# A change to a kernel

A Trainium2 kernel in raw Bass. Each change is traced through the code before it is run; then its result is given, and at the end why.

## The inputs

From the reference program:

~~~python
D_MODEL = 1024
BATCH = 1
SEQ = 128
DEPTH = 2
DEC_BATCH = 1
DEC_SEQ = 256
PAST_LEN = 128
GRID_W = 64
HEAD_DIM = 64
A_HEADS = 4
A_KV = 2
WINDOW = 128
B_HEADS = 4
B_KV = 2
Q_BLOCK = 128
ROPE_THETA = 10000.0
ROPE_QUARTER = HEAD_DIM // 4
SSM_HEADS = 8
SSM_HEAD_DIM = 64
D_SSM = SSM_HEADS * SSM_HEAD_DIM
SSM_GROUPS = 2
SSM_STATE = 64
CONV_W = 3
CHUNK = 128
XBC_DIM = D_SSM + 2 * SSM_GROUPS * SSM_STATE
D_MIX = A_HEADS * HEAD_DIM + B_HEADS * HEAD_DIM + D_SSM
IN_SIZES = (A_HEADS * HEAD_DIM, A_KV * HEAD_DIM, A_KV * HEAD_DIM,
            B_HEADS * HEAD_DIM, B_KV * HEAD_DIM, B_KV * HEAD_DIM,
            D_SSM, XBC_DIM, 2 * SSM_HEADS)
D_IN = (A_HEADS + 2 * A_KV + B_HEADS + 2 * B_KV) * HEAD_DIM + D_SSM + XBC_DIM + 2 * SSM_HEADS
N_EGROUPS = 4
EXPERTS_PER_GROUP = 4
N_EXPERTS = N_EGROUPS * EXPERTS_PER_GROUP
TOP_K_IN_GROUP = 2
D_EXPERT = 256
EPS = 1e-6
kernel_name = 'hymba_prefix_diffusion_step'
f32 = jnp.float32
~~~

The reference program's inputs, by name, type and shape:

~~~text
x_prompt: float32 [1, 128, 1024]
x_sample: float32 [1, 256, 1024]
cache_a_k: float32 [1, 2, 128, 2, 64]
cache_a_v: float32 [1, 2, 128, 2, 64]
cache_b_k: float32 [1, 2, 128, 2, 64]
cache_b_v: float32 [1, 2, 128, 2, 64]
state_ssm_fwd: float32 [1, 2, 8, 64, 64]
state_ssm_bwd: float32 [1, 2, 8, 64, 64]
c: float32 [1, 1024]
c_ctx: float32 [1024]
norm1_g: float32 [2, 1024]
norm2_g: float32 [2, 1024]
final_norm_g: float32 [1024]
w_ada: float32 [2, 1024, 6144]
b_ada: float32 [2, 6144]
w_in: float32 [2, 1024, 2320]
a_sink: float32 [2, 4]
q_norm_g: float32 [2, 64]
k_norm_g: float32 [2, 64]
conv_w: float32 [2, 3, 768]
conv_b: float32 [2, 768]
dt_bias: float32 [2, 2, 8]
a_log: float32 [2, 2, 8]
d_skip: float32 [2, 8]
ssm_norm_g: float32 [2, 512]
w_out: float32 [2, 1024, 1024]
w_router_group: float32 [2, 1024, 4]
b_router_group: float32 [2, 4]
w_router_expert: float32 [2, 1024, 16]
b_router_expert: float32 [2, 16]
w_gate: float32 [2, 16, 1024, 256]
w_up: float32 [2, 16, 1024, 256]
w_down: float32 [2, 16, 256, 1024]
~~~

## The kernel

This version passes the check below. Parts that the changes do not touch are left out, as marked.

~~~python
from contextlib import ExitStack
import numpy as np
import concourse.bass as bass
from concourse import mybir
from concourse.alu_op_type import AluOpType as ALU
ACT = mybir.ActivationFunctionType
F32 = mybir.dt.float32
F32R = mybir.dt.float32r
BF16 = mybir.dt.bfloat16
I32 = mybir.dt.int32
AX = mybir.AxisListType
P = 128
DEPTH, D, SEQ, DEC = 2, 1024, 128, 256
KD = D // P
TILES = (SEQ + DEC) // P
TOK = TILES * P
HD = 64
NH, NKV = 4, 2
SH, SG, DS = 8, 2, 512
XBC, DT = 768, 16
DT_PAD = 32
D_IN = 2320
OFF_B, OFF_Z, OFF_XBC, OFF_DT = 512, 1024, 1536, 2304
# ... lines 24 to 28 left out
PIECE = 2048
# ... lines 30 to 41 left out
R_N1, R_N2, R_BADA, R_CW, R_CB, R_SG = 0, 8, 16, 64, 82, 88
N_PROW = 92
T_DTB, T_AL, T_DSK, T_SINK, T_BG, T_BE, T_GQK = 0, 16, 32, 40, 44, 48, 64
# ... lines 45 to 48 left out
R_PICK = R_EIGHT + DT
N_PCOL = R_PICK + 2 * (NG + NE)
# ... lines 51 to 68 left out
    key = np.arange(DEC)[None, :]
# ... lines 70 to 101 left out
        for name, at in (("dt_bias", T_DTB), ("a_log", T_AL), ("d_skip", T_DSK), ("a_sink", T_SINK),
                         ("b_router_group", T_BG), ("b_router_expert", T_BE)):
# ... lines 104 to 119 left out
PAIRS = len(HEADS) // 2
# ... lines 121 to 139 left out
UNITS = [u for e in range(NE + 1) for u in
         ([("gua", e), ("gub", e)] if e < NE else []) + ([("down", e - 1)] if e else [])]
# ... lines 142 to 150 left out
def moe_steps(p):
# ... lines 152 to 160 left out
    for e in range(NE + 1):
        if e < NE:
            s.append(("gua", p, e))
        if e:
            s.append(("turn_hid", p, e - 1))
        if e == NE:
            s.append(("scatter_ahead", p))
        if e < NE:
            s += behind("gua", e) + [("gub", p, e), ("hid", p, e)] + behind("gub", e)
        if e:
            s += [("down", p, e - 1)] + behind("down", e - 1)
# ... lines 172 to 179 stand in the diff
    s += [("rows", 0, m) for m in range(TILES)] + [("rows", 1, m) for m in range(TILES)]
    def rows(g, m):
        return [("rows", 2 * g, m), ("rows", 2 * g + 1, m)]
    s += [("ssm_in", 0)] + rows(1, 0) + [("seg", 0), ("rest", 1), ("prep", 0)] + rows(1, 1)
    s += [("ssm_y", 0), ("ssm_in", 1), ("seg", 1), ("w_split", 4), ("rest", 2), ("prep", 1)] + rows(1, 2) + [("turn_qk", 0)]
    s += [("ssm_y", 1), ("ssm_in", 2), ("w_split", 5), ("rows", 4, 0), ("seg", 2), ("rows", 4, 1), ("rows", 4, 2), ("turn_qk", 1), ("prep", 2)]
    s += [("rows", 5, m) for m in range(TILES)] + [("ssm_y", 2), ("silu_z",)]
    burst = 6 if l else 3
    s += ada[early:burst]
    heads = head_steps()
    at = heads.index(("scores", 2))
    heads[at:at] = [("ssm_off", 1)]
    at = heads.index(("scores", 3))
    heads[at:at] = [("ssm_off", 2)]
    at = heads.index(("scale", PAIRS - 1)) + 1
# ... lines 195 to 201 stand in the diff
        want = min(len(rest), len(rest) * (i + 1) * 3 // (len(heads) * 2)) if i < len(heads) // 3 else \
            len(rest) // 2 + (len(rest) - len(rest) // 2) * (i + 1 - len(heads) // 3) // (len(heads) - len(heads) // 3)
        s += rest[done:want]
# ... lines 205 to 213 stand in the diff
    if l == DEPTH - 1:
        experts = [x for x in experts if x not in (("split_hi", 0, 0), ("split_lo", 0, 0))]
    else:
        for part in ("split_hi", "split_lo"):
            experts.remove((part, 0, 1))
# ... lines 219 to 227 stand in the diff
        experts[at + 2:at + 2] = [("x_low", 0), ("x_high", 1)]
    return s + experts + [("more",)]
def build(nc, a, a_out):
    PASSES = TILES
    pieces = []
    late = set()
    more_pieces = []
    STEPS = [layer_steps(l) for l in range(DEPTH)]
    for l in range(DEPTH):
        first_late = None
        for s in STEPS[l]:
            if s == ("scores", 0):
                first_late = len(pieces)
            if s[0] == "xbc":
                if l == 0:
                    pieces.append(("first", 0, 0))
                for i in range(2 if l in ROUNDED else 0, KD // 2):
                    pieces.append(("xbc", l, i))
                    if l == 0:
                        pieces += [("first", 0, j) for j in (2 * i + 1, 2 * i + 2) if j < KD]
                pieces += [("win", l, p) for p in range(5)] + [("w_hi", l, 2), ("win", l, 5), ("w_hi", l, 4), ("h_hi", l, 0),
                                                               ("h_hi", l, 1), ("w_hi", l, 5)]
            elif s[0] == "ada":
                if s[2:] == (1, 0) and l in ROUNDED:
                    pieces += [("xbc", l, 0), ("xbc", l, 1)]
                pieces.append(s)
# ... lines 254 to 260 stand in the diff
    for s in more_steps():
        if s[0] in ("gua", "gub", "down"):
            more_pieces.append(s)
    held_by = {}
    for l in range(DEPTH):
        held_by.update({("win", l, 4): ("xbc", l, 3), ("win", l, 5): ("win", l, 0), ("w_hi", l, 2): ("xbc", l, 2),
                        ("w_hi", l, 4): ("win", l, 1), ("w_hi", l, 5): ("xbc", l, 2),
                        ("h_hi", l, 0): ("xbc", l, 0), ("h_hi", l, 1): ("xbc", l, 1)})
    for l in ROUNDED:
        held_by.update({("win", l, 0): ("ada", l, 1, 0), ("win", l, 1): ("ada", l, 1, 1),
# ... lines 271 to 273 left out
        return key[0] in ("w_hi", "h_hi")
# ... lines 275 to 279 left out
    for n, key in enumerate(pieces):
        if key in late:
            layer = 0 if n < pieces.index(("xbc", 1, 0)) else 1
# ... lines 283 to 289 left out
        if key in held_by:
# ... lines 291 to 293 left out
        elif key in [("ada", x, 1, k) for x in ROUNDED for k in (2, 3)]:
# ... lines 295 to 304 left out
        for n, key in enumerate(more_pieces):
            key = (key[0], l, *key[1:])
            place[key], in_slot[key] = more_slots[n % len(more_slots)], n // len(more_slots) + 1
    with ExitStack() as ctx:
        def sb(name, shape, dt=F32, c=ctx):
            return c.enter_context(nc.sbuf_tensor(name, shape, dt))[:]
# ... lines 311 to 336 left out
        pcol = sb("pcol", [P, N_PCOL])
# ... lines 338 to 344 left out
        silu_c = sb("silu_c", [P, KD, 32])
        ada_rows = sb("ada_rows", [P, 512])
        mods = sb("mods", [P, DEPTH, 48, 2])
# ... lines 348 to 447 left out
        psum = ctx.enter_context(nc.psum_tensor("psum", [P, 8, 512], F32))[:]
# ... lines 449 to 489 left out
        def fill(key, b=None):
# ... lines 491 to 503 left out
        def bank(key):
            return psum[:, uses[key][0], :]
# ... lines 506 to 509 left out
        def was_read(key):
            return read_sem(key), 1
# ... lines 512 to 545 left out
        def wx(name, l, i):
            return sig[name], per[name] * ROUNDED.index(l) + i + 1
        def hx(name, l, c):
            return sig[name], per[name] * ROUNDED.index(l) + c + 1
# ... lines 550 to 558 left out
        def gathered(eng, copy, l, p, t, i):
            key = ("xg", l, p, t, i)
            eng.wait_ge(*full(key))
            copy(xg[i][:, :, t, :], bank(key).rearrange("p (g s) -> p g s", g=NG)).then_inc(*was_read(key))
        for l in range(DEPTH):
            for n in range(4):
                release["wout", l, n] = (sig["mlo"], per["mlo"] * l + n + 1)
# ... lines 566 to 572 left out
        def _(pe):
            ident = c_("ident")
            def ada(l, t, k):
                key = ("ada", l, t)
                pe.wait_ge(*landed(("ada", l, t, k)))
                w = slot(("ada", l, t, k))
# ... lines 579 to 589 stand in the diff
                    last.then_inc(*used(("ada", l, t, k)))
# ... lines 591 to 597 stand in the diff
                pe.wait_ge(*fill(key, b))
                for i in range(n):
                    last = pe.matmul(bank(key), ident_b, mask_b.rearrange("p b k -> p (b k)"), start=True, stop=True,
                                     skip_group_check=True)
                    if i == n - 2:
                        last.then_inc(*filled(key))
# ... lines 604 to 614 left out
            def unread(n):
                for _ in range(n):
                    pe.matmul(psum[:, 0, 0:P], ones, ones, start=True, stop=True, skip_group_check=True)
# ... lines 618 to 674 left out
            def router(l, c):
# ... lines 676 to 685 left out
            def moe(l, kind, arg):
# ... lines 687 to 711 left out
                elif kind == "gather":
# ... lines 713 to 715 left out
                    for n in range(KD * arg[1], KD * (arg[1] + 1)):
# ... lines 717 to 720 left out
                        for m in range(TILES):
# ... lines 722 to 726 left out
                            elif first_use:
                                pe.wait_ge(*taken(("hrow", l, m, half)))
# ... lines 729 to 815 left out
            for l in range(DEPTH):
                for step in STEPS[l]:
# ... lines 818 to 829 left out
                    elif kind == "xbc":
# ... lines 831 to 833 left out
                        for i in range(KD // 2):
# ... lines 835 to 839 left out
                            for kk in range(2):
# ... lines 841 to 854 left out
                                if k % 4 == 3:
                                    for q in range(4):
                                        at = k - 3 + q
# ... lines 858 to 928 left out
                    elif kind == "turn_qk":
# ... lines 930 to 933 left out
                        for t in range(2):
                            pe.wait_ge(*fill(("qkT", l, m, t)))
                            dst = bank(("qkT", l, m, t))
                            for i in range(3):
                                at = t * OFF_B + i * P
# ... lines 939 to 1025 left out
                    elif kind == "scores":
# ... lines 1027 to 1045 left out
                        if m:
                            for kv in range(NKV):
                                last = pe.matmul(dsts[kv][:, DEC:TOK], qkT[half[kv], 3 * t + i, m * P:(m + 1) * P],
                                                 ckT[half[kv], l, t, :], start=False, stop=True,
                                                 skip_group_check=True)
# ... lines 1051 to 1067 left out
                    elif kind == "values":
# ... lines 1069 to 1072 left out
                        pe.wait_ge(*fill(("values", l, b)))
                        dst = bank(("values", l, b))
                        chunks = 1 if m == 0 else 3
                        for c in range(chunks):
                            for kv in range(NKV):
                                at = t * OFF_B + 384 + kv * HD
# ... lines 1079 to 1083 left out
                        last.then_inc(*filled(("values", l, b)))
# ... lines 1085 to 1092 left out
                    elif kind == "wout":
                        for n, (half, part) in enumerate(OUT_UNITS):
# ... lines 1095 to 1103 left out
                            for c in range(4 * half, 4 * half + 4):
                                cols = slice((c % 4) * P, (c % 4 + 1) * P)
                                if part:
                                    pe.wait_ge(*fill(("wout", l, c), (0, 1, 2, 3, 4, 0, 1, 5)[c]))
                                dst = bank(("wout", l, c))
                                for k in range(4):
                                    for i, (w, x) in enumerate(((hi, a_hi), (hi, a_lo), (lo, a_hi))):
                                        last = pe.matmul(dst[:, 0:TOK], w[:, k, cols], x[:, k, :],
                                                         start=(part == 1 and k == 0 and i == 0),
                                                         stop=(part == 0 and k == 3 and i == 2))
                                if not part:
                                    last.then_inc(*filled(("wout", l, c)))
                                if n == 0 and c == 0:
# ... lines 1117 to 1122 stand in the diff
                                    router(l, 4)
                            if part:
                                last.then_inc(out_spent, 1)
                    elif kind == "router":
                        router(l, arg[0])
                    elif kind == "hrow":
                        m, half = arg
                        pe.wait_ge(sig["scaled"], per["scaled"] * l + (2 * KD if half else 6))
                        pe.wait_ge(*fill(("hrow", l, m, half), ((2, 3, 4), (1, 5, 6))[half][m]))
                        dst = bank(("hrow", l, m, half))
                        for j in range(4):
                            pe.matmul(dst[:, j * P:(j + 1) * P], aT[:, 4 * half + j, m * P:(m + 1) * P], ident, start=(j == 0),
                                      stop=False, is_transpose=True, skip_group_check=True)
                    elif kind == "hshift":
# ... lines 1137 to 1139 left out
                        pe.matmul(bank(("hrow", l, m, half)), std_r[0:96, m * P:(m + 1) * P],
                                  blk[0:96, 1 if m else 0, 4 * half:4 * half + 4, :].rearrange("p c n -> p (c n)"), start=False,
                                  stop=True, skip_group_check=True).then_inc(*filled(("hrow", l, m, half)))
                    elif kind == "token":
                        pe.wait_ge(sig["roots"], per["roots"] * l + 1)
                        pe.wait_ge(*fill(("token", l), 0))
                        dst = bank(("token", l))
                        for m in range(TILES):
                            last = pe.matmul(dst[:, m:m + 1], root[0:1, 1, m * P:(m + 1) * P], ones[0:1, 0:1], start=True,
                                             stop=True, skip_group_check=True)
                        last.then_inc(*filled(("token", l)))
                    elif kind == "logits":
                        n = NG + NE
                        pe.wait_ge(*taken(("logitsT", l)))
                        pe.wait_ge(*fill(("logits", l), 0))
                        dst = bank(("logits", l))
                        for m in range(TILES):
                            at = R_PICK + (n if m else 0)
                            last = pe.matmul(dst[:, m * n:(m + 1) * n], lgT[:, m * P:(m + 1) * P], pcol[:, at:at + n], start=True,
                                             stop=True, skip_group_check=True)
                        last.then_inc(*filled(("logits", l)))
                    elif kind == "rank":
# ... lines 1162 to 1169 left out
                        for m in range(1, TILES):
                            pe.matmul(dst[:, m * NG:every], ones, goh[:, 0:every - m * NG], start=False,
                                      stop=(m == TILES - 1), skip_group_check=True)
                        last = pe.matmul(dst[:, every:2 * every], ones, goh, start=True, stop=True, skip_group_check=True)
# ... lines 1174 to 1198 left out
        def _(sp):
            sp.dma_start(pcol, a["pcol"]).then_inc(pcol_in, 16)
            for two in range(KD // 2):
                sp.dma_start(xT[:, 2 * two:2 * two + 2, :], a["xT"][:, 2 * two:2 * two + 2, :]).then_inc(x_in[two], 16)
            def load(key):
                dst = slot(key)
                kind, l, at = key[0], key[1], key[2:]
                if kind == "first":
# ... lines 1207 to 1213 stand in the diff
                    src = a["w_rows"][l, at[0]]
                elif kind == "wout":
                    src = a["w_out"][l, OUT_UNITS[at[0]][0], OUT_UNITS[at[0]][1]]
                elif kind == "down":
                    src = a["w_down"][l, at[1]].rearrange("(f p) n -> p f n", p=P)
                    dst = dst.rearrange("p (f n) -> p f n", f=2)
                else:
                    src = a["w_gu"][l, at[1], 0 if kind == "gua" else 1]
                if key == ("first", 0, 0):
                    half = PIECE // 2
                    sp.dma_start(dst[:, 0:half], src[:, 0:half]).then_inc(first_in, 16)
                    dst, src = dst[:, half:PIECE], src[:, half:PIECE]
# ... lines 1226 to 1234 left out
            behind_rows = [pieces[pieces.index(("w_hi", l, 5)) + 1] for l in range(DEPTH)]
            until_experts = pieces[0:pieces.index(("gua", 0, 0, 0))]
            for n, key in enumerate(pieces):
# ... lines 1238 to 1257 left out
                last_unit = pieces.index(("down", l, 0, NE - 1))
                sp.wait_ge(sig["flag"], l + 1)
                over = sp.value_load(flag[0:1, l:l + 1], min_val=0, max_val=1)
                with sp.If(over != 0):
                    for former in pieces[last_unit - (RING - HELD) + 1:last_unit + 1]:
# ... lines 1263 to 1274 left out
            sp.wait_ge(out_sem, 6 * 16 * DEPTH)
        @block.scalar
        def _(act):
            act.preload_act_table_set("natural_log_exp_and_others")
            act.wait_ge(pcol_in, 16)
            act.activation(small[:, 0:16], pcol[:, 2 * N_PROW + 8:2 * N_PROW + 24], ACT.Exp, scale=-1.0)\
                .then_inc(setup_act, 1)
# ... lines 1282 to 1289 stand in the diff
                    for former in held[l].values():
                        act.wait_ge(*release[former])
                elif n == 1:
                    act.wait_ge(*full(("turn", l, len(HEADS) - 1)))
                elif n == 2:
                    act.wait_ge(out_spent, 2 * l + 1)
                else:
                    act.wait_ge(*full(("wout", l, 3)))
                act.copy(splits[out_split(n)][:, 0, :], slot(("wout", l, n))).then_inc(sig["mhi"], 1)
            def split_win(l, p):
# ... lines 1300 to 1304 left out
                act.copy(win_hi(l, p), slot(("win", l, p))).then_inc(sig["in_hi"], 1)
            def x_split(l, i):
                act.wait_ge(*landed(("xbc", l, i)))
                if i == 2:
                    act.wait_ge(sig["wx_spent"], ROUNDED.index(l) + 1)
                elif i == 3:
                    act.wait_ge(*release["xbc", l, 1])
                act.copy(wx_hi[:, i % 2, :, :], x_of(l, i)).then_inc(sig["wx_hi"], 1)
# ... lines 1313 to 1318 left out
            def weighted(c):
                act.activation(hT[:, c, :], xT[:, c, :], ACT.Copy, scale=pcol[:, 2 * N_PROW + c:2 * N_PROW + c + 1])
            def squares(l, n, chunks=range(KD)):
# ... lines 1322 to 1324 left out
                for c in chunks:
                    if l or n:
                        act.wait_ge(*taken(("wout", l, c) if n else ("sc", l - 1, 0, c)))
# ... lines 1328 to 1341 left out
            def x_high(l, c):
                if c >= 2:
                    act.wait_ge(sig["routed"], per["routed"] * l + c - 1)
                act.copy(x_hi[:, c % 2, :], xT[:, c, :]).then_inc(sig["scaled"], 1)
            def row_norm(l):
                key = ("ss", l, 1)
                act.wait_ge(*full(key))
                act.activation(root[:, 0, :], bank(key)[:, 0:TOK], ACT.Ln, bias=eps_col, scale=1.0 / D).then_inc(*was_read(key))
# ... lines 1350 to 1352 left out
            def norm(l, n):
# ... lines 1354 to 1356 left out
                act.activation(src[:, 0:TOK], src[:, 0:TOK], ACT.Ln, bias=eps_col, scale=1.0 / D).then_inc(act_step, 1)
# ... lines 1358 to 1366 left out
                for c in range(KD):
                    act.wait_ge(sig["hx"], per["hx"] * (l - 1) + (1, 2, 3, 3, 4, 4, 4, 4)[c])
                    for j, part in ((0, slice(0, P)), (1, slice(P, TOK))):
                        ins = act.activation(hT_hi[:, c, part], hT[:, c, part], ACT.Identity, scale=amul[:, l, 0, c, j:j + 1],
                                             bias=mods[:, l, SH1 + c, j:j + 1])
                    ins.then_inc(sig["hx_hi"], 1)
                x_split(l, 2)
            def moe(l, kind, arg):
                if kind == "weights":
# ... lines 1376 to 1380 left out
                    act.copy(cwT, bank(key)[0:2 * EPG, :]).then_inc(*was_read(key))
                    if p:
                        moe(l, "selT", (p,))
                elif kind == "selT":
                    p = arg[0]
                    for g in range(NG):
# ... lines 1387 to 1389 left out
                        act.copy(selT[:, g, :], src[:, 0:TOK]).then_inc(*was_read(key))
# ... lines 1391 to 1401 left out
                elif kind == "split_hi":
# ... lines 1403 to 1411 left out
                    elif n == 1:
                        act.wait_ge(*full(("wout", l, KD - 1)))
                    else:
                        act.wait_ge(*full(("ss", l, 1)))
                    act.copy(splits[unit_split(n)][:, 0, :], slot(key)).then_inc(raised("whi", l, p), 1)
                elif kind == "turn_hid":
# ... lines 1418 to 1421 left out
                    act.copy(hidT[:, e % 2, :], src[:, 0:2 * P]).then_inc(raised("hthi", l, p), 1)
                elif kind == "down":
                    p, e = arg
                    if e % EPG == EPG - 1:
                        g = e // EPG
                        for half in range(2):
                            act.wait_ge(*full(("yg", l, p, g, half)))
                            src = bank(("yg", l, p, g, half))
                            act.copy(y_hi[:, g, half * 512:(half + 1) * 512], src).then_inc(raised("yhi", l, p), 1)
# ... lines 1431 to 1433 left out
            for l in range(DEPTH):
                for step in STEPS[l]:
                    kind, arg = step[0], step[1:]
                    if kind == "norm":
# ... lines 1438 to 1448 left out
                        else:
                            norm(l, 0)
                        if not (l or arg[0]):
                            for j in range(KD):
                                key = ("first", 0, j)
                                act.wait_ge(*full(key))
                                act.copy(ada_rows[:, 0:2 * P], bank(key)[:, 0:2 * P]).then_inc(*was_read(key))
# ... lines 1456 to 1462 stand in the diff
                    elif kind == "w_split":
                        if l or arg[0] > 1:
                            split_win(l, arg[0])
                        if l in ROUNDED and arg[0] == 0:
                            x_split(l, 3)
                    elif kind == "h_split" and l in ROUNDED:
                        continue
                    elif kind == "h_split":
# ... lines 1471 to 1476 left out
                        act.copy(hT_hi[:, part, :], hT[:, part, :]).then_inc(sig["in_hi"], 1)
                    elif kind == "xbc":
# ... lines 1479 to 1481 left out
                        def middle_tap(c):
                            key = ("xbc", l, c)
                            act.wait_ge(*full(key))
                            cw = pcol[:, l * N_PROW + R_CW + 6 + c:l * N_PROW + R_CW + 6 + c + 1]
                            cb = pcol[:, l * N_PROW + R_CB + c:l * N_PROW + R_CB + c + 1]
                            act.activation(xbc[:, c, :], bank(key)[:, 0:TOK], ACT.Identity, scale=cw, bias=cb).then_inc(sig["conv"], 1)
# ... lines 1488 to 1493 left out
                        act.activation(dtw[:, 2, :], dtw[:, 1, :], ACT.Ln, bias=one_col).then_inc(sig["dt_r"], 1)
# ... lines 1495 to 1508 left out
                    elif kind == "rows":
# ... lines 1510 to 1516 left out
                        if g == 2:
                            act.copy(z[:, m, :], src).then_inc(*was_read(key))
# ... lines 1519 to 1521 left out
                        act.copy(row[:, m, g * 512 + 256:(g + 1) * 512], src[:, 256:512]).then_inc(*was_read(key))
                    elif kind == "prep":
                        m = arg[0]
                        act.wait_ge(sig["bss"], per["bss"] * l + m + 1)
                        act.activation(nrm[:, 8:14], nrm[:, 0:6], ACT.Ln, bias=eps_col, scale=1.0 / HD).then_inc(act_step, 1)
                        act.wait_ge(act_step, act_steps())
                        act.activation(nrm[:, 16:22], nrm[:, 8:14], ACT.Exp, scale=-0.5).then_inc(sig["brs"], 1)
                    elif kind == "turn_qk":
                        m = arg[0]
                        for t in range(2):
# ... lines 1532 to 1534 left out
                            act.copy(qkT[:, 3 * t:3 * t + 3, m * P:(m + 1) * P], src).then_inc(*was_read(key))
                    elif kind == "ssm_in":
# ... lines 1537 to 1543 left out
                        act.copy(xs, src).then_inc(*was_read(key))
# ... lines 1545 to 1552 left out
                        for h in range(SH):
                            ins = act.activation(cbw[:, h, :], c_("incl_f"), ACT.Identity, scale=dtd[:, m, h:h + 1],
                                                 bias=dts[:, m, SH + h:SH + h + 1])
# ... lines 1556 to 1562 left out
                    elif kind == "ssm_y":
                        if arg[0] == 0:
# ... lines 1565 to 1567 left out
                            act.copy(stout.rearrange("p a b n -> p (a b n)"), src).then_inc(*was_read(key))
# ... lines 1569 to 1589 left out
                    elif kind == "turn":
                        v = arg[0]
                        for u in (2 * v, 2 * v + 1):
# ... lines 1593 to 1597 left out
                            if b >= 2:
                                act.wait_ge(*full(("values", l, b - 2)))
                            act.copy(pT[:, b % 2, kv, 0:chunks, i, :],
                                     src[:, 0:chunks * P].rearrange("p (c k) -> p c k", k=P)).then_inc(*was_read(key))
                    elif kind == "gate_norm":
# ... lines 1603 to 1607 left out
                        act.activation(nrm[:, 27:30], nrm[:, 24:27], ACT.Ln, bias=eps_col, scale=1.0 / DS).then_inc(act_step, 1)
# ... lines 1609 to 1617 left out
                    elif kind == "o_split":
                        for b in range(len(BLOCKS)):
                            act.wait_ge(*taken(("values", l, b)))
                        act.copy(o_hi, oT).then_inc(sig["ohi"], 1)
# ... lines 1622 to 1627 left out
                    elif kind == "token":
                        key = ("token", l)
                        act.wait_ge(*full(key))
                        act.copy(rtok, bank(key)[:, 0:TILES]).then_inc(*was_read(key))
# ... lines 1632 to 1634 left out
                    elif kind == "h_hi":
                        m, half = arg
                        act.wait_ge(*full(("hrow", l, m, half)))
                        src = bank(("hrow", l, m, half)).rearrange("p (t s) -> p t s", t=4)
                        act.wait_ge(*taken(("token", l)))
# ... lines 1640 to 1651 left out
            norm(DEPTH, 0)
# ... lines 1653 to 1667 left out
        def _(dve):
# ... lines 1669 to 1672 left out
            dve.memset(silu_c, 0.0).then_inc(dve_step, 1)
            dve.wait_ge(dve_step, dve_steps())
            dve.wait_ge(setup_act, 1)
            ts(small[:, 0:16], small[:, 0:16], 1.0, None, ALU.add).then_inc(dve_step, 1)
            dve.wait_ge(dve_step, dve_steps())
            dve.reciprocal(small[:, 16:32], small[:, 0:16]).then_inc(dve_step, 1)
            dve.wait_ge(dve_step, dve_steps())
            tt(silu_c[:, :, 0:2].rearrange("p k j -> p j k"), pcol[:, 2 * N_PROW + 8:2 * N_PROW + 24].rearrange("p (j k) -> p j k", j=2),
               small[:, 16:32].rearrange("p (j k) -> p j k", j=2), ALU.mult).then_inc(siluc_ready, 1)
# ... lines 1682 to 1693 stand in the diff
                    stt(amul[:, l, n, :, :], mods[:, l, sc:sc + KD, :], 1.0,
                             gain.unsqueeze(2).to_broadcast((P, KD, 2)), ALU.add, ALU.mult).then_inc(dve_step, 1)
                    dve.wait_ge(dve_step, dve_steps())
            def fold(c, squared, base):
                dve.wait_ge(squared, base + c + 1)
                ins = tt(sq[:, 0, :], sq[:, 0, :], sq[:, c, :], ALU.add)
# ... lines 1700 to 1704 left out
            for c in range(FIRST_FOLD + 1, KD):
                dve.wait_ge(sig["sq"], c + 1)
                ins = tt(sq[:, FIRST_FOLD, :], sq[:, FIRST_FOLD, :], sq[:, c, :], ALU.add)
# ... lines 1708 to 1712 left out
            def first(j):
# ... lines 1714 to 1716 left out
                bias = pcol[:, R_BADA:R_BADA + 2 * KD].rearrange("p (i c) -> p c i", i=2)[:, j, :]
                mod = mods[:, 0, 0:2 * KD, :].rearrange("p (i c) j -> p c i j", i=2)[:, j, :, :]
                tt(mod, src, bias.unsqueeze(2).to_broadcast((P, 2, 2)), ALU.add).then_inc(*was_read(key))
                dve.wait_ge(*taken(key))
                ts(amul[:, 0, 0, j, :], mods[:, 0, SC1 + j, :], 1.0, pcol[:, R_N1 + j:R_N1 + j + 1], ALU.add, ALU.mult)\
                    .then_inc(dve_step, 1)
                dve.wait_ge(dve_step, dve_steps())
            def norm(l, n):
# ... lines 1725 to 1784 left out
                dve.tensor_copy(sides[:, 0, :], c_("after"))
                dve.tensor_copy(sides[:, 1, :], c_("before"))
# ... lines 1787 to 1791 left out
            def out_lo(l, n):
                dve.wait_ge(sig["mhi"], per["mhi"] * l + n + 1)
                hi, lo = splits[out_split(n)][:, 0, :], splits[out_split(n)][:, 1, :]
                tt(lo, slot(("wout", l, n)), hi.bitcast(F32), ALU.subtract).then_inc(sig["mlo"], 1)
# ... lines 1796 to 1818 left out
            def shift_parts(l):
# ... lines 1820 to 1823 left out
                bias = tab[:, l, T_BG:T_BG + n]
# ... lines 1825 to 1846 left out
            def first_of(out, eq, scratch, mi):
                iota4 = c_("iota", 4).unsqueeze(1).to_broadcast((P, TILES, 4))
                stt(scratch, eq, -100.0, iota4, ALU.mult, ALU.add).then_inc(dve_step, 1)
# ... lines 1850 to 1853 left out
            def select(l, p, slots):
                for m in range(TILES):
                    tt(sel[:, m, :, :], c_("iota").unsqueeze(1).to_broadcast((P, NG, P)),
                       slots[:, m, :].unsqueeze(2).to_broadcast((P, NG, P)), ALU.is_equal).then_inc(raised("sel", l, p), 1)
# ... lines 1858 to 1906 left out
            for l in range(DEPTH):
                for step in STEPS[l]:
# ... lines 1909 to 1930 left out
                    elif kind == "xbc":
# ... lines 1932 to 1934 left out
                        def side_taps(c):
# ... lines 1936 to 1946 left out
                            stt(xbc[:, c, P:TOK - 1], src[:, P + 1:TOK], cw[2], xbc[:, c, P:TOK - 1],
                                              ALU.mult, ALU.add).then_inc(*was_read(key))
# ... lines 1949 to 1952 left out
                        bias = tab[:, l, T_DTB:T_DTB + DT].unsqueeze(1).to_broadcast((P, TILES, DT))
                        tt(dtw[:, 0, :].rearrange("p (m n) -> p m n", n=DT),
                                         src[:, TOK:TOK + TILES * DT].rearrange("p (m n) -> p m n", n=DT), bias, ALU.add).then_inc(*was_read(key))
# ... lines 1956 to 1960 left out
                        ts(dtw[:, 4, :], dtw[:, 1, :], 1.0, None, ALU.add).then_inc(dve_step, 1)
# ... lines 1962 to 1972 left out
                        tt(dtw[:, 3, :], dtw[:, 3, :], dtw[:, 2, :], ALU.add).then_inc(dve_step, 1)
                        dve.wait_ge(dve_step, dve_steps())
                        stt(dts.rearrange("p m n -> p (m n)"), dtw[:, 0, :], 0.0, dtw[:, 3, :], ALU.max, ALU.add).then_inc(dve_step, 1)
# ... lines 1976 to 1989 left out
                    elif kind == "prep":
# ... lines 1991 to 1997 left out
                        dve.tensor_reduce(nrm[:, 0:6], tmp[:, 2, 0:6 * HD].rearrange("p (h d) -> p h d", d=HD),
                                                        AX.X, ALU.add).then_inc(sig["bss"], 1)
# ... lines 2000 to 2003 left out
                        tt(b6h, b6h, nrm[:, 16:22].unsqueeze(2).to_broadcast((P, 6, HD)), ALU.mult).then_inc(dve_step, 1)
# ... lines 2005 to 2047 left out
                    elif kind == "ssm_y":
# ... lines 2049 to 2053 left out
                        tt(y[:, m, :], src, yx, ALU.add).then_inc(*was_read(key))
                        if m:
# ... lines 2056 to 2068 left out
                            tt(hin[:, d, :], src[:, 0:256], hin[:, d, :], ALU.add).then_inc(*was_read(key))
                    elif kind == "ssm_off":
                        m = arg[0]
                        dve.wait_ge(*taken(("ydiag", l, m)))
                        for g in range(2):
# ... lines 2074 to 2077 left out
                            tt(tmp[:, g, :].rearrange("p (d h n) -> p d h n", d=2, h=4), src,
                                             dec.unsqueeze(3).to_broadcast((P, 2, 4, HD)), ALU.mult).then_inc(*was_read(key))
# ... lines 2080 to 2082 left out
                        for d in range(2):
                            tt(ym, ym, tmp[:, 0:2, d * 256:(d + 1) * 256], ALU.add).then_inc(dve_step, 1)
# ... lines 2085 to 2103 left out
                    elif kind == "scale":
# ... lines 2105 to 2111 left out
                        if t == 0:
                            dve.wait_ge(sig["es"], per["es"] * l + sum(1 for x in range(v + 1) if HEADS[2 * x][1] == 0))
                            tt(att[:, 4, two], den, att[:, 3, two], ALU.add).then_inc(dve_step, 1)
# ... lines 2115 to 2155 left out
                    elif kind == "wout":
# ... lines 2157 to 2175 left out
                        dve.tensor_reduce(shift_sum, shift_wr, AX.X, ALU.add).then_inc(sig["shift_wr"], 1)
# ... lines 2177 to 2197 left out
                    elif kind == "logits":
# ... lines 2199 to 2202 left out
                        dve.wait_ge(*taken(("token", l)))
# ... lines 2204 to 2216 left out
                    elif kind == "combine":
# ... lines 2218 to 2221 left out
                        tt(e16.rearrange("p m (g j) -> p m g j", g=NG),
                                lg[:, :, NG:n].rearrange("p m (g j) -> p m g j", g=NG),
                                rt[:, 0, :, :].unsqueeze(3).to_broadcast((P, TILES, NG, EPG)), ALU.mult).then_inc(dve_step, 1)
                        dve.wait_ge(dve_step, dve_steps())
                        dve.tensor_reduce(rt[:, 10, :, :], e16.rearrange("p m (g j) -> p m j g", g=NG), AX.X, ALU.add).then_inc(dve_step, 1)
# ... lines 2227 to 2233 left out
                        stt(rt[:, 12, :, :], rt[:, 11, :, :], -BIG, rt[:, 10, :, :], ALU.mult, ALU.add).then_inc(dve_step, 1)
# ... lines 2235 to 2243 left out
                        dve.tensor_reduce(col(13, 2), rt[:, 2, :, :], AX.X, ALU.add).then_inc(dve_step, 1)
                        dve.wait_ge(dve_step, dve_steps())
                        dve.wait_ge(sig["shares"], per["shares"] * l + 2)
                        stt(col(15, 0), col(3, 0), 1.0, col(13, 2), ALU.add, ALU.mult).then_inc(dve_step, 1)
# ... lines 2248 to 2255 left out
                        tt(rt[:, 1, :, :], rt[:, 16, :, :], rt[:, 17, :, :], ALU.add).then_inc(dve_step, 1)
# ... lines 2257 to 2269 left out
                    elif kind == "h_lo":
# ... lines 2271 to 2275 left out
                        dve.wait_ge(*taken(("token", l)))
                        stt(h_lo[:, m, part, :], bank(key).rearrange("p (t s) -> p t s", t=4), rtok[:, m:m + 1],
                            h_hi[:, m, part, :].bitcast(F32), ALU.mult, ALU.subtract).then_inc(*was_read(key))
                    elif kind == "rank":
# ... lines 2280 to 2283 left out
                        stt(rt[:, 4, :, :], src[:, 0:every].rearrange("p (m g) -> p m g", g=NG), 1.0, rt[:, 0, :, :],
                            ALU.add, ALU.mult).then_inc(dve_step, 1)
                        dve.wait_ge(dve_step, dve_steps())
                        select(l, 0, rt[:, 4, :, :])
                        dve.tensor_reduce(rt[:, 5, 0, :], src[:, every:2 * every].rearrange("p (m g) -> p g m", g=NG),
                                          AX.X, ALU.add).then_inc(*was_read(key))
                    elif kind == "more":
                        dve.wait_ge(sig["flag"], l + 1)
                        over = dve.value_load(flag[0:1, l:l + 1], min_val=0, max_val=1)
                        with dve.If(over != 0):
# ... lines 2294 to 2296 left out
                            for c in range(1, KD - 2):
                                if c > 1:
                                    dve.wait_ge(more_sig[l]["fold"], c - 1)
                                tt(sq[:, 0, :], sq[:, 0, :], sq[:, c, :], ALU.add).then_inc(more_sig[l]["fold"], 1)
# ... lines 2301 to 2304 left out
        def _(pool):
# ... lines 2306 to 2308 left out
            for l in range(DEPTH):
                for step in STEPS[l]:
# ... lines 2311 to 2329 left out
                    tt(yx.rearrange("p (h n) -> p h n", h=SH), xh,
                                    skip[:, m, :].unsqueeze(2).to_broadcast((P, SH, HD)), ALU.mult).then_inc(sig["yx"], 1)
# ... lines 2332 to 2370 left out
~~~

## The check

Each version is built for the chip and then run in the instruction-level simulator with its race detector on. The run must end, and the outputs must be finite and agree with the reference within bounds. A version can fail by a data race, a semaphore race, a deadlock, NaN or inf, wrong values, a read of memory that it has not written, or a refusal by the build. The simulator fills memory that was never written with NaN and refuses most reads of bytes that still belong to an earlier tile.

## Change 1, to the kernel above

~~~diff
--- before.py
+++ after.py
@@ -172,8 +172,11 @@
     return s + [("scatter", p)]
 def more_steps():
     return [s for p in range(1, TILES) for s in moe_steps(p)]
+def last_piece(t):
+    return KD - 1 if t < 2 else KD // 2 - 1
+IN_WOUT = ({(2, KD - 2): 0, (2, KD - 1): 1, (3, 4): 2, (3, 5): 3}, {(2, KD - 2): 0})
 def layer_steps(l):
-    ada = [("ada", l, t, k) for t in (1, 2) for k in range(KD)]
+    ada = [("ada", l, t, k) for t in (1, 2, 3) for k in range(last_piece(t) + 1)]
     ahead = [("ada", l + 1, 0, k) for k in range(KD)] if l + 1 < DEPTH else []
     early = 4 if l else 0
     s = [("norm", 0)] + ada[:early] + [("w_split", 0), ("h_split", 0), ("w_split", 1), ("h_split", 1), ("w_split", 2), ("xbc",)]
@@ -195,7 +198,7 @@
     heads[at:at] = [("wsplit", 0)]
     at = heads.index(("scores", 2))
     heads[at:at] = [("turn_qk", 2)]
-    rest = ada[burst:8] + [("ada_turn", l, 1)] + ada[8:14]
+    rest = ada[burst:8] + [("ada_turn", l, 1)] + ada[8:10]
     done = 0
     for i, h in enumerate(heads):
         s.append(h)
@@ -205,9 +208,11 @@
         done = want
     at = s.index(("values", len(BLOCKS) - 1))
     s[at:at] = [("turn_mix",)]
-    s += ada[14:15] + [("o_split",)] + ada[15:] + [("wsplit", 1), ("wout",), ("router", KD - 3)]
-    s += [("norm", 1), ("router", KD - 2)] + [("hrow", m, 0) for m in range(TILES)] + [("router", KD - 1)] + ahead[:2]
-    s += [("raw",), ("hrow", 0, 1), ("token",), ("hrow", 1, 1), ("logits",)] + [("hshift", m, 0) for m in range(TILES)] + [("hrow", 2, 1)]
+    s += ada[10:11] + [("o_split",)] + ada[11:12] + [("wsplit", 1), ("wout",), ("router", KD - 3)]
+    s += [("norm", 1), ("router", KD - 2)] + [("hrow", m, 0) for m in range(TILES)] + [("router", KD - 1)]
+    s += ada[13:15] if l else [("ada_turn", l, 3)]
+    s += [("raw",), ("hrow", 0, 1), ("token",), ("hrow", 1, 1)] + (ada[15:] if l else ahead[:2])
+    s += [("logits",)] + [("hshift", m, 0) for m in range(TILES)] + [("hrow", 2, 1)]
     s += [("h_hi", m, 0) for m in range(TILES)] + [("shares",), ("h_lo", 0, 0), ("rank",)] + [("hshift", m, 1) for m in range(TILES)]
     s += ahead[2:4] + [("h_hi", m, 1) for m in range(TILES)] + [("h_lo", m, half) for half in range(2) for m in range(TILES) if m or half]
     experts = moe_steps(0)
@@ -219,9 +224,8 @@
             experts.insert(experts.index(("split_hi", 0, 2)), (part, 0, 1))
     at = experts.index(("combine",))
     experts[at:at] = ahead[4:]
-    if ahead:
-        at = experts.index(("gua", 0, 3))
-        experts[at:at] = [("ada_turn", l + 1, 0)]
+    at = experts.index(("gua", 0, 3))
+    experts[at:at] = [("ada_turn", l + 1, 0) if ahead else ("ada_turn", l, 3)]
     if l + 1 in ROUNDED:
         at = experts.index(("turn_hid", 0, NE - 1))
         experts[at:at] = [("x_high", 0)]
@@ -254,7 +258,7 @@
             elif s[0] == "wsplit":
                 pieces.append(("wout", l, s[1]))
             elif s[0] == "wout":
-                pieces += [("wout", l, i) for i in (2, 3)]
+                pieces += [("wout", l, i) for i in (2, 3)] + [("ada", l, 3, k) for k in IN_WOUT[l].values()]
             elif s[0] in ("gua", "gub", "down"):
                 pieces.append((s[0], l, *s[1:]))
         late.update(pieces[first_late:])
@@ -579,11 +583,19 @@
                 first_one = k == (2 if t == 1 and l in ROUNDED else 0)
                 if first_one:
                     pe.wait_ge(*fill(key, 7))
-                for q in range(4):
-                    last = pe.matmul(psum[32 * q:32 * q + 32, 7, :], silu_c[:, k, :], w[:, q * 512:(q + 1) * 512],
-                                     start=first_one, stop=(k == KD - 1), skip_group_check=True,
-                                     tile_position=(0, 32 * q))
-                if k == KD - 1:
+                if t < 2:
+                    for q in range(4):
+                        last = pe.matmul(psum[32 * q:32 * q + 32, 7, :], silu_c[:, k, :], w[:, q * 512:(q + 1) * 512],
+                                         start=first_one, stop=(k == KD - 1), skip_group_check=True,
+                                         tile_position=(0, 32 * q))
+                else:
+                    for i in range(2):
+                        for q in range(4):
+                            at = D * i + 256 * q
+                            last = pe.matmul(psum[32 * q:32 * q + 32, 7, 0:256], silu_c[:, 2 * k + i, :], w[:, at:at + 256],
+                                             start=(k == 0 and i == 0), stop=(k == last_piece(t) and i == 1),
+                                             skip_group_check=True, tile_position=(0, 32 * q))
+                if k == last_piece(t):
                     last.then_inc(*filled(key))
                     used_with(("ada", l, t, k), key)
                 else:
@@ -591,7 +603,7 @@
             def ada_turn(l, t):
                 pe.wait_ge(*taken(("ada", l, t)))
                 pe.wait_ge(*fill(("adaT", l, t), 7))
-                for i in range(4):
+                for i in range(4 if t < 2 else 2):
                     last = pe.transpose(psum[:, 7, i * P:(i + 1) * P], ada_rows[:, i * P:(i + 1) * P], ident)
                 last.then_inc(*filled(("adaT", l, t)))
             def keep(key, n, b):
@@ -1117,6 +1129,8 @@
                                     ada_turn(l, 2)
                                 elif n == 1 and c == 0:
                                     shift(l)
+                                if (n, c) in IN_WOUT[l]:
+                                    ada(l, 3, IN_WOUT[l][n, c])
                                 if half and part:
                                     router(l, c - 4)
                                 elif half and c == 6:
@@ -1207,7 +1221,11 @@
                     src = a["first"][at[0]]
                 elif kind == "ada":
                     t, k = at
-                    src = a["w_ada"][l, k * P:(k + 1) * P, t * PIECE:(t + 1) * PIECE]
+                    if t < 2:
+                        src = a["w_ada"][l, k * P:(k + 1) * P, t * PIECE:(t + 1) * PIECE]
+                    else:
+                        src = a["w_ada"][l, 2 * k * P:(2 * k + 2) * P, (t + 2) * D:(t + 3) * D].rearrange("(i p) n -> p i n", p=P)
+                        dst = dst.rearrange("p (i n) -> p i n", i=2)
                 elif kind == "xbc":
                     src, dst = a["w_xbc"][l, at[0]], dst[:, 0:2 * (XBC + DT_PAD)]
                 elif kind == "win":
@@ -1282,8 +1300,8 @@
             def ada(l, t):
                 key = ("ada", l, t)
                 act.wait_ge(*full(key))
-                src = bank(key)
-                act.copy(ada_rows, src).then_inc(*was_read(key))
+                n = 512 if t < 2 else 256
+                act.copy(ada_rows[:, 0:n], bank(key)[:, 0:n]).then_inc(*was_read(key))
             def out_hi(l, n):
                 act.wait_ge(*landed(("wout", l, n)))
                 if n == 0:
@@ -1456,7 +1474,7 @@
                                 if j == KD - 2:
                                     for p in range(2):
                                         split_win(0, p)
-                    elif kind == "ada" and arg[2] == KD - 1:
+                    elif kind == "ada" and arg[2] == last_piece(arg[1]) or kind == "ada_turn" and arg == (0, 3):
                         ada(arg[0], arg[1])
                     elif kind == "x_high":
                         x_split(l + 1, arg[0])
@@ -1682,12 +1700,14 @@
             def ada(l, t):
                 key = ("adaT", l, t)
                 dve.wait_ge(*full(key))
-                src = bank(key).rearrange("p (i q j) -> p q i j", i=4, q=4)[:, :, :, 0:2]
-                bias = pcol[:, l * N_PROW + R_BADA + 16 * t:l * N_PROW + R_BADA + 16 * (t + 1)]
-                tt(mods[:, l, 16 * t:16 * (t + 1), :].rearrange("p (q i) j -> p q i j", q=4), src,
-                   bias.rearrange("p (q i) -> p q i", q=4).unsqueeze(3).to_broadcast((P, 4, 4, 2)), ALU.add).then_inc(*was_read(key))
+                n = 4 if t < 2 else 2
+                at = 4 * n * t if t < 2 else (t + 2) * KD
+                src = bank(key)[:, 0:n * P].rearrange("p (i q j) -> p q i j", i=n, q=4)[:, :, :, 0:2]
+                bias = pcol[:, l * N_PROW + R_BADA + at:l * N_PROW + R_BADA + at + 4 * n]
+                tt(mods[:, l, at:at + 4 * n, :].rearrange("p (q i) j -> p q i j", q=4), src,
+                   bias.rearrange("p (q i) -> p q i", q=4).unsqueeze(3).to_broadcast((P, 4, n, 2)), ALU.add).then_inc(*was_read(key))
                 dve.wait_ge(*taken(key))
-                if t != 1:
+                if t in (0, 2):
                     n = t // 2
                     sc = (SC1, SC2)[n]
                     gain = pcol[:, l * N_PROW + (R_N1, R_N2)[n]:l * N_PROW + (R_N1, R_N2)[n] + KD]
~~~

### Trace

1. The diff in order.
 - `last_piece`, `IN_WOUT`, `ada` in `layer_steps`: t=2 and t=3 have four pieces each instead of t=2 having eight.
 - `rest` and the tail slices: the later pieces move into and behind `wout`; `("ada_turn", l, 3)` is new.
 - Experts: a turn before `("gua", 0, 3)` in both layers.
 - `pieces`: t=3 entries after `wout` 2 and 3.
 - PE `ada`, `ada_turn`: 256-column matmuls and two transposes in bank 7.
 - PE `wout`: calls `ada(l, 3, ...)`.
 - SP `load`: two row chunks by 1024 columns.
 - ACT `ada` and its dispatch: 256 columns of `ada_rows`.
 - DVE `ada`: indices of `mods` and `pcol`.

2. Is each piece issued exactly once? The list has indices 0..7 for t=1, 8..11 for t=2 (k 0..3) and 12..15 for t=3. Layer 0 has `burst` 3, so `rest` is five t=1 pieces, the turn, and indices 8 and 9: eight entries. The first branch gives at most 8·3·(i+1)//(2·heads), reaching 4 at a third of the heads; the other ends at 4+4=8. Layer 1 has 2+1+2=5 entries, reaching 2 and then 5. Indices 10 and 11 follow around `o_split`. Layer 0 takes 12..15 from `IN_WOUT[0]` with k 0,1,2,3. Layer 1 takes 12 from `IN_WOUT[1]`, 13 and 14 from `ada[13:15]`, and 15 from `ada[15:]`. All 16 appear once in each layer, in ascending k.

3. Do the weights meet the right stationary chunks? For t=2, k=0 the DMA takes rows 0:256 and columns 4·1024:5·1024, and `"(i p) n -> p i n"` puts row chunk i at slot columns 1024·i. The PE reads `at = D * i + 256 * q`: 0, 256, 512, 768 for i=0 and 1024 to 1792 for i=1, the last ending at 2048, which equals `PIECE`. The operand `silu_c[:, 2 * k + i, :]` is chunk 2k+i; k=3, i=1 gives 7, the last. The DMA has 128·2 runs of 4 KiB on each side, 128 partitions outermost, and an SBUF destination that stays in its partition. It is legal.

4. Can the start flags erase a partial sum? `start` holds only at k=0, i=0, once for each q, and each q writes its own 32 partitions. The Trainium skill's PSUM page says that `first_mm` clears bits for the bank on the quadrants written, so four starts touch four disjoint quadrants. Later matmuls accumulate in columns 0:256. `first_one` is k==0 for t=2 and 3, so `fill(key, 7)` precedes the starts. The filled increment falls on k=3, i=1, q=3, the last matmul; earlier pieces take the `used` branch.

5. The column mapping back. The row at partition 32q+j, column 128i+n holds model column 256q+128i+n, chunk 2q+i. After the two transposes, psum partition n, column 128i+32q+j holds it. DVE splits 256 columns as (i=2, q=4, j=32), keeps j 0:2, and writes `(q i)` with q=4, so chunk 2q+i. With t=2, `at` is 32 and spans 32:40; with t=3 it spans 40:48, the end of the 48 entries. The bias spans R_BADA+32:+40 and +40:+48, ending at 64, which is R_CW. For t=0 and 1, n=4 and `4 * n * t` is 0 and 16, as before. All operands are [P,4,n,2], with one PSUM input.

6. Is the t=2 gain still computed from written bytes? `t in (0, 2)` selects `SC2` for t=2. That constant's line is left out; the columns are cut in blocks of D, with SC1 in block 1, and block 4 is what t=2 now supplies. `dve.wait_ge(*taken(key))` precedes the `stt`. Block 5 arrives by t=3, and its readers are in left-out lines; the turn stands before the fourth expert's `gua`, or earlier in layer 0.

7. Does every copy to `ada_rows` run, and in order? ACT matches `arg[2] == last_piece(arg[1])`: k=7 for t=0 and 1, k=3 for t=2, and (1,3,3). Layer 0's t=3 has no step of kind `ada`, so `kind == "ada_turn" and arg == (0, 3)` fires the copy. `and` binds before `or`, and `arg` is the tuple (0, 3). Layer 1's (1,3) turn does not fire a second copy.

8. Can that copy overwrite rows a transpose still reads? ACT first waits `full(("ada", 0, 3))`, raised on a PE matmul at `wout` (3,5), issued after `ada_turn(l, 2)` at n=0, c=0. The TensorE page says matmuls complete in program order, so those transposes are done. The next copy, (1,0), waits for k=7 of that group, which PE issues after `ada_turn(0, 3)`. For layer 1's t=3 the same argument holds after its t=2 turn. The transposes read columns 0:256, exactly what was copied.

9. Can the turns deadlock? At (0,3) PE waits for ACT's copy. ACT reaches it at the same step, after its `norm` work, whose PE inputs lie in steps `wout`, `norm` and `router` as far as the printed order shows. The PE line that sums squares is left out. DVE waits for adaT at the same step, before `raw`. The next `ahead[:2]` fills bank 7 only after that read. Layer 1 raises its full at k=3, after `hrow` (1,1), and turns in the experts, with nothing of `ada` between.

10. Who else holds bank 7 while t=3 is open? `wout` uses 0 to 5, `hrow` 1 to 6, token and logits 0. Formerly (1,0) was open in bank 7 in layer 0 from behind the last router until `gua` 3, so that stretch of layer 0 has it free. New in layer 0 is the stretch from `wout` (2,6) to the last router. The banks of `logitsT` and `ss` are in left-out lines; bank 6 is last to be reused, by `hrow` (2,1) after `logits`, and bank 0 is free again for `token`. No printed line puts either in 7, and `fill(key, 7)` guards the entry.

11. Does the ring still turn? Each layer has 16 pieces of t≥1 as before, so positions outside the moved stretch keep their counts. SP order is `wout` 2, 3, then t=3 k 0.., and PE consumes them at (2,6), (2,7), (3,4), (3,5). The split of unit 3 waits for its load and for `full(("wout", l, 3))`, complete in n=1, before (2,6). `release` of the last piece goes through `used_with`. The ring's length is left out, but earlier occupants precede these uses.

12. The indexing, flags and copies all close. The riskiest new access is the t=3 accumulation in bank 7 inside `wout`, closed by `pe.wait_ge(*fill(key, 7))` and by the order of the PE queue. Left-out bank choices keep a deadlock possible. The forecast is a pass.

Verdict before the run: it passes the check (chance of passing: 77 in 100).

### Result

The version passed the check. It also gave the right result on a Trainium2 chip.

## Why change 1 passed

A near version deadlocked:

~~~text
DeadlockException: Deadlock detected!
simulate(): machine quiescent with 10 timeline(s) still parked — deadlock:
  Core 0: ACT waits for PE, PE waits for ACT.
  The program has branches, so an instruction said to be still to come may never run.
  Core 0: ACT is stuck at I-9728 (TensorCopy, kernel.py:1649): bank0_full (Sem100) is 18 and must be >= 19. PE I-1363 (Matmult, kernel.py:1162) would add 1, but comes 11 instructions after I-1350, where PE is stuck; 41 more instructions would add to it.
[cut]
~~~

From that version to this one:

~~~diff
--- before.py
+++ after.py
@@ -1475,5 +1475,5 @@
                                     for p in range(2):
                                         split_win(0, p)
-                    elif kind == "ada" and arg[2] == last_piece(arg[1]) or kind == "ada_turn" and arg == [0, 3]:
+                    elif kind == "ada" and arg[2] == last_piece(arg[1]) or kind == "ada_turn" and arg == (0, 3):
                         ada(arg[0], arg[1])
                     elif kind == "x_high":
~~~

The fragile place is layer 0's t=3 copy. Its four pieces are issued inside `wout` through `IN_WOUT[0]`, so `STEPS[0]` holds no ("ada", 0, 3, 3) step and `arg[2] == last_piece(arg[1])` can never fire for it. Only `kind == "ada_turn" and arg == (0, 3)` makes ACT run `ada(0, 3)`. `arg` is `step[1:]` of a tuple, hence a tuple, and it matches.

The near version compares it with `[0, 3]`. In Python a tuple never equals a list, so ACT skips the copy and nothing raises `taken(("ada", 0, 3))`. On PE, `ada_turn` begins with `pe.wait_ge(*taken(("ada", l, t)))`, and that wait never ends.

ACT goes on to a copy waiting for `bank0_full` at 19, which holds 18. This is likely `act.copy(rtok, ...)` of the "token" step. PE's token matmul into bank 0 stands behind "ada_turn" and "hrow" (0, 1) in the step list. That fits the message: the needed increment comes 11 instructions after I-1350, where PE is stuck. The message does not print I-1350's own wait, so naming it as the `taken` wait is likely.

The rule comes from the code: each wait for a count not yet reached needs an issued increment.

The trace in hindsight. Step 7 decided it: it saw that layer 0 has no "ada" step for t=3 and that `arg` is the tuple (0, 3). 

Steps 6, 9, 10 and 11 rested partly on left-out lines: the value of `SC2` and the readers of block 5, the sum-of-squares line, the banks of `logitsT` and `ss`, and the ring's length. The pass settles those doubts for the simulator's schedule and its race detector: no deadlock, no race, right values. The chip run separately gave the right result. Step 9 did not say that the turn hangs if step 7's copy is skipped; the near version shows it.

To carry over. When a change moves pieces of work off the step list that several engines walk, check that each engine's dispatch still fires once for the moved group, including the operand types in its comparison, before trusting the waits on it.
